# A change to a kernel

A Trainium2 kernel in raw Bass. Each change is traced through the code before it is run; then its result is given, and at the end why.

## The inputs

From the reference program:

~~~python
D_MODEL = 1024
BATCH = 1
SEQ = 1024
DEPTH = 1
N_Q_HEADS = 16
N_KV_HEADS = 4
HEAD_DIM = 64
ROT_DIM = HEAD_DIM // 4
ROPE_THETA = 500000.0
WINDOW = 128
BLOCK = 128
CONV_DIM = D_MODEL
CONV_WIDTH = 31
D_FF = 4 * D_MODEL
N_BRANCH = 2
EPS = 1e-6
Q_W = N_Q_HEADS * HEAD_DIM
KV_W = N_KV_HEADS * HEAD_DIM
GATE_W = N_BRANCH * D_MODEL
IN_W = Q_W + 2 * KV_W + 2 * CONV_DIM + GATE_W
kernel_name = "hybrid_swa_sink_conformer_conv_gated_block"
_drawn_inputs = setup_inputs
def setup_inputs(seed: int = 0) -> dict:
    key = jax.random.key(seed)
    ks = jax.random.split(key, 20)
    f32 = jnp.float32
    n = lambda k, shape, scale: jax.random.normal(k, shape, f32) * scale
    L = DEPTH
    return {
        "x": n(ks[0], (BATCH, SEQ, D_MODEL), 1.0),
        "norm1_g": 1.0 + n(ks[1], (L, D_MODEL), 0.02),
        "w_in": n(ks[2], (L, D_MODEL, IN_W), D_MODEL ** -0.5),
        "gate_b": n(ks[3], (L, GATE_W), 0.02),
        "q_norm_g": 1.0 + n(ks[4], (L, HEAD_DIM), 0.02),
        "k_norm_g": 1.0 + n(ks[5], (L, HEAD_DIM), 0.02),
        "sinks": n(ks[6], (L, N_Q_HEADS), 0.5),
        "w_attn_out": n(ks[7], (L, Q_W, D_MODEL), Q_W ** -0.5),
        "conv_w": n(ks[8], (L, CONV_WIDTH, CONV_DIM), CONV_WIDTH ** -0.5),
        "conv_b": n(ks[9], (L, CONV_DIM), 0.02),
        "conv_norm_g": 1.0 + n(ks[10], (L, CONV_DIM), 0.02),
        "conv_norm_b": n(ks[11], (L, CONV_DIM), 0.02),
        "w_conv_out": n(ks[12], (L, CONV_DIM, D_MODEL), CONV_DIM ** -0.5),
        "w_out": n(ks[13], (L, D_MODEL, D_MODEL), D_MODEL ** -0.5),
        "norm2_g": 1.0 + n(ks[14], (L, D_MODEL), 0.02),
        "w_up": n(ks[15], (L, D_MODEL, D_FF), D_MODEL ** -0.5),
        "w_down": n(ks[16], (L, D_FF, D_MODEL), D_FF ** -0.5),
    }
def setup_inputs(seed=0):
    import zlib
    import numpy as np
    out = dict(_drawn_inputs(seed))
    spreads = {}
    factors = {'norm1_g': 6.23,
     'gate_b': 8.0,
     'q_norm_g': 8.0,
     'k_norm_g': 8.0,
     'sinks': 200.0,
     'conv_b': 15.528,
     'conv_norm_g': 79.833,
     'conv_norm_b': 76.433,
     'norm2_g': 8.784}
    for name, (base, spread) in spreads.items():
        noise = np.random.default_rng([zlib.crc32(name.encode()), seed]).standard_normal(out[name].shape)
        drawn = base * np.exp(spread * noise) if base else spread * noise
        out[name] = __import__('jax').numpy.asarray(drawn.astype(out[name].dtype))
    for name, factor in factors.items():
        out[name] = (out[name] * factor).astype(out[name].dtype)
    return out
~~~

## The kernel

This version passes the check below. Parts that the changes do not touch are left out, as marked.

~~~python
from contextlib import ExitStack
import numpy as np
import concourse.bass as bass
from concourse import mybir
F32 = mybir.dt.float32
F32R = mybir.dt.float32r
ALU = mybir.AluOpType
ACT = mybir.ActivationFunctionType
AX = mybir.AxisListType
P = 128
D = 1024
S = 1024
KC = D // P
TT = S // P
HN = 512
N_Q, N_KV, HD = 16, 4, 64
GRP = N_Q // N_KV
ROT = HD // 4
HALF = ROT // 2
# ... lines 20 to 22 left out
TAPS = 31
PAD = TAPS - 1
# ... lines 25 to 30 left out
SLOTS = 4
# ... lines 32 to 39 left out
T_MID = N_QKV
# ... lines 41 to 47 left out
NG = TT * N_KV
# ... lines 49 to 55 left out
CSTEPS = 2 * TAPS
# ... lines 57 to 65 left out
N_VEC = 56
class Count:
    def __init__(self, engine, sem):
        self.engine, self.sem, self.n = engine, sem, 0
    def add(self, instruction):
# ... lines 71 to 73 left out
    def wait(self, n=None):
# ... lines 75 to 79 left out
def hybrid_block(nc, x, norm1_g, w_in, gate_b, q_norm_g, k_norm_g, sinks, w_attn_out, conv_w, conv_b,
                 conv_norm_g, conv_norm_b, w_conv_out, w_out, norm2_g, w_up, w_down, cos_t, sin_t, out):
    x_tiles = x[0].rearrange("(t p) d -> t p d", p=P)
    out_tiles = out[0].rearrange("(t p) d -> t p d", p=P)
    base = 16896
    KB = 1024
    with ExitStack() as ctx:
        def sb(name, kb, shape, dt=F32):
            return nc.alloc_sbuf_tensor_at(name, shape, dt, offset=base + int(kb * KB))
        def sem(name):
            return ctx.enter_context(nc.semaphore(name))
# ... lines 91 to 96 left out
        x_tok = sb("x_tok", 64, [P, TT, D])
        q_tok = sb("q_tok", 64, [P, TT, Q_W])
        o_raw = sb("o_raw", 64, [P, TT, KC, P])
        o_lo = sb("o_lo", 64, [P, TT, KC, P], F32R)
        y = sb("y", 64, [P, KC, S])
        c_lo = sb("c_lo", 64, [P, KC, S], F32R)
        x2 = sb("x2", 64, [P, TT, D])
        kv_tok = sb("kv_tok", 96, [P, TT, 2 * KV_W])
        cos_sb = sb("cos_sb", 112, [P, TT, HALF])
        sin_sb = sb("sin_sb", 112.25, [P, TT, HALF])
        gq = sb("gq", 112.5, [P, HD])
        gk = sb("gk", 112.75, [P, HD])
        ga = sb("ga", 96, [P, KC, S])
        c_hi = sb("c_hi", 96, [P, KC, S], F32R)
        xr = sb("xr", 96, [P, TT, D])
# ... lines 112 to 117 left out
        w_hi = [sb(f"w_hi{i}", 128 + 8 * i, [P, D], F32R) for i in range(SLOTS)]
        w_raw = [sb(f"w_raw{i}", 132 + 8 * i, [P, D]) for i in range(SLOTS)]
        w_lo = [sb(f"w_lo{i}", 132 + 8 * i, [P, D], F32R) for i in range(SLOTS)]
        junk = sb("junk", 160, [P, D])
        cw_rows = sb("cw_rows", 164, [32, D])
        vec_rows = sb("vec_rows", 168, [N_VEC, P])
        k_t = sb("k_t", 160, [P, 2, S])
        v_sb = sb("v_sb", 168, [P, TT, KV_W])
        squares = sb("squares", 184, [P, 4, HN])
        rope_tmp = [sb(f"rope_tmp{i}", 192 + 2 * i, [P, TT, 8, HALF]) for i in range(4)]
        head_ss = sb("head_ss", 200, [P, TT, 8])
        head_rs = sb("head_rs", 200.25, [P, TT, 8])
        probs = [sb(f"probs{i}", 184 + 4 * i, [P, GRP, 2 * P]) for i in range(2)]
        pt = [sb(f"pt{i}", 192 + 4 * i, [P, 2, HN]) for i in range(2)]
        q_t = [sb(f"q_t{i}", 200 + 2 * i, [P, HN]) for i in range(2)]
        mask = sb("mask", 204, [P, 2 * P])
        o_hi = sb("o_hi", 160, [P, TT, KC, P], F32R)
        gb = sb("gb", 160, [P, KC, S])
# ... lines 136 to 143 left out
        diag = sb("diag", 196, [P, TT, P])
# ... lines 145 to 148 left out
        mean_w = sb("mean_w", (small + 512) / KB, [P, P])
        vec = sb("vec", (small + 1024) / KB, [P, N_VEC])
        cw = sb("cw", (small + 1248) / KB, [P, KC, 32])
        sink = sb("sink", (small + 2272) / KB, [P, N_Q])
        stat = sb("stat", (small + 2336) / KB, [P, 48])
        y_dram = nc.dram_tensor("y_spilled", (KC, P, S), F32).ap()
        ma_dram = nc.dram_tensor("ma_spilled", (KC, P, S), F32).ap()
        def glu_of(c):
            return glu_early[c] if c < EARLY else glu_late
        def y_of(c):
            return y_early[c] if c < EARLY else y_late[c % 2]
        ps = ctx.enter_context(nc.psum_tensor("ps", [P, 8, HN], F32))
# ... lines 161 to 167 stand in the diff
        s_seen = sem("weights_seen")
        s_hi = sem("weights_hi_split")
        s_split = sem("weights_split")
        s_begun = sem("tiles_begun")
# ... lines 172 to 177 stand in the diff
        s_xd = sem("x_diagonals")
        s_xT = sem("x_transposed")
        s_hhi = sem("h_hi_ready")
        s_h = sem("h_ready")
        s_qkvp = sem("qkv_partial")
        s_qkvs = sem("qkv_summed")
        s_sq = sem("head_squares")
        s_ss = sem("head_squares_summed")
        s_ms = sem("head_mean_square")
# ... lines 187 to 193 left out
        s_sc = sem("scores")
# ... lines 195 to 209 left out
        s_cg = sem("conv_gate")
# ... lines 211 to 219 left out
        s_gb = sem("gate_b_ready")
# ... lines 221 to 233 left out
        s_mb = sem("y_conv_read")
        s_ms2 = sem("merged")
        s_mhi = sem("m_hi_ready")
        s_m = sem("m_ready")
        s_x2in = sem("x_reloaded")
        s_xa = sem("residual_added")
        s_op = sem("out_partial")
        s_os = sem("out_summed")
# ... lines 242 to 259 left out
        def row_tile(w, k0, c0):
            return w[bass.ds(k0, 2 * P), bass.ds(c0, HN)].rearrange("(k p) n -> p k n", p=P)
        @block.sync
        def _(sp):
            def load(n, slot, src, wait=True):
                if wait:
                    sp.wait_ge(s_begun, n - SLOTS + 2)
                k = src.shape[1]
                sp.dma_start(w_raw[slot][:, :].rearrange("p (k n) -> p k n", k=k), src).then_inc(s_landed[slot], 16)
            for t in range(TT):
# ... lines 270 to 275 stand in the diff
            for i, (kind, f) in enumerate(MIDDLE):
                n = T_MID + i
                if n == T_GB + 3 or n == T_GB + 4:
                    sp.wait_ge(s_begun, T_GB + 1)
                    for c in range(KC - 1) if n == T_GB + 3 else [KC - 1]:
                        sp.wait_ge(s_sp[c], 16)
                        sp.dma_start(y[:, c, :], y_dram[c]).then_inc(s_yin[c], 16)
                w, c0 = {"g": (w_in, COL_G), "a": (w_in, COL_A), "A": (w_in, COL_GATE), "B": (w_in, COL_GATE2),
                         "Y": (w_attn_out, 0)}[kind]
                load(n, n % SLOTS, column_tile(w[0], c0 + f * P))
            for f in range(N_YB):
                n = T_YB + f
                if f == 3:
                    sp.wait_ge(s_begun, T_YB + 1)
                    sp.wait_ge(s_masp, 16 * KC)
                    for c in range(KC):
                        sp.dma_start(ma[:, c, :], ma_dram[c]).then_inc(s_mal, 16)
                load(n, n % SLOTS, column_tile(w_conv_out[0], f * P))
            for j in range(N_OUT):
                n = T_OUT + j
                if j == 3:
                    sp.wait_ge(s_begun, T_OUT + 1)
                    for t in range(TT):
                        sp.dma_start(xr[:, t, :], x_tiles[t]).then_inc(s_x2in, 16)
                load(n, n % SLOTS, row_tile(w_out[0], 2 * P * (j % 4), (j // 4) * HN))
            for s in range(2):
                load(T_MLP + s, s, column_tile(w_up[0], s * P))
            with sp.Fori(0, NFG - 1) as g:
                for s in range(2):
                    load(T_MLP + 2 + 4 * g + s, 2 + s, column_tile(w_up[0], (2 * g + 2 + s) * P))
                for s in range(2):
                    load(T_MLP + 4 + 4 * g + s, s, row_tile(w_down[0], g * FFG, s * HN))
            for s in range(2):
                load(N_TILES - 2 + s, 2 + s, row_tile(w_down[0], FF - FFG, s * HN))
            for t in range(TT):
                sp.wait_ge(s_ds, 16 * (NFG - 1) + 8 + t + 1)
                sp.dma_start(out_tiles[t], x2[:, t, :]).then_inc(s_out, 16)
            sp.wait_ge(s_out, 16 * TT)
        @block.gpsimd
        def _(pool):
            pool.memset(cw_rows[:, :], 0.0).then_inc(s_cwzero, 1)
            pool.memset(ident[:, :], 0.0).then_inc(s_ident, 1)
            pool.memset(mean_w[:, :], 1.0 / D).then_inc(s_ident, 1)
            pool.memset(mask[:, :], 0.0).then_inc(s_ident, 1)
            pool.wait_ge(s_ident, 3)
            pool.affine_select(out=ident[:, :], in_=ident[:, :], compare_op=ALU.not_equal, fill=1.0,
                               base=0, pattern=[[-1, P]], channel_multiplier=1).then_inc(s_ident, 1)
            pool.affine_select(out=mask[:, 0:P], in_=mask[:, 0:P], compare_op=ALU.is_gt, fill=NEG,
                               base=0, pattern=[[1, P]], channel_multiplier=-1).then_inc(s_ident, 1)
            pool.affine_select(out=mask[:, P:2 * P], in_=mask[:, P:2 * P], compare_op=ALU.is_ge, fill=NEG,
                               base=0, pattern=[[-1, P]], channel_multiplier=1).then_inc(s_ident, 1)
            def split(i, s):
# ... lines 328 to 330 left out
                pool.wait_ge(s_hi, SLOTS * i + s + 1)
                pool.tensor_tensor(w_lo[s][:, :], w_raw[s][:, :], w_hi[s][:, :].bitcast(F32),
                                   ALU.subtract).then_inc(s_split, 1)
            with pool.Fori(0, N_TILES // SLOTS) as i:
                for s in range(SLOTS):
                    split(i, s)
        @block.tensor
        def _(pe):
            def column_product(n, slot, b, rhs_hi, rhs_lo, ks=range(KC)):
                pe.wait_ge(s_split, n + 1)
                wh = w_hi[slot][:, :].rearrange("p (k m) -> p k m", k=KC)
                wl = w_lo[slot][:, :].rearrange("p (k m) -> p k m", k=KC)
                for k in ks:
                    first, last = k == 0, k == KC - 1
                    for h in range(2):
                        o = ps[:, b + h, :]
                        mm = pe.matmul(o, wh[:, k, :], rhs_hi(k, h), start=first, stop=False)
                        if first and h == 0:
                            mm.then_inc(s_begun, 1)
                        pe.matmul(o, wh[:, k, :], rhs_lo(k, h), start=False, stop=False)
                    for h in range(2):
                        o = ps[:, b + h, :]
                        mm = pe.matmul(o, wl[:, k, :], rhs_hi(k, h), start=False, stop=last)
                return mm
            def row_product(b, lhs_hi, lhs_lo, slot, begins):
                wh = w_hi[slot][:, :].rearrange("p (k n) -> p k n", k=2)
                wl = w_lo[slot][:, :].rearrange("p (k n) -> p k n", k=2)
                for k in range(2):
                    mm = pe.matmul(ps[:, b, :], lhs_hi(k), wh[:, k, :], start=k == 0, stop=False)
                    if begins and k == 0:
                        mm.then_inc(s_begun, 1)
                    pe.matmul(ps[:, b, :], lhs_hi(k), wl[:, k, :], start=False, stop=False)
                    mm = pe.matmul(ps[:, b, :], lhs_lo(k), wh[:, k, :], start=False, stop=k == 1)
                return mm
# ... lines 365 to 371 stand in the diff
            mm.then_inc(s_tab, 1)
            def transposed(src, half, c, i, free, done, ready):
# ... lines 374 to 379 stand in the diff
                    mm = pe.matmul(ps[:, b, j * P:(j + 1) * P], src[:, 4 * half + j, c * P:(c + 1) * P],
                                   diag[:, 4 * half + j, :], start=True, stop=True)
                mm.then_inc(done, 1)
            def h_transposes(half):
                for c in range(KC):
                    transposed(x_tok, half, c, half * KC + c, s_h, s_xT, s_xd)
            h_transposes(0)
            j = 0
            for g in range(3):
                for kp in range(4):
                    pe.wait_ge(s_split, 4 * g + kp + 1)
                    for t in range(TT):
# ... lines 392 to 398 left out
                        mm = row_product(t, lambda k: h_hi[:, 2 * kp + k, t * P:(t + 1) * P],
                                         lambda k: h_lo[:, 2 * kp + k, t * P:(t + 1) * P], kp, t == 0)
                        mm.then_inc(s_qkvp, 1)
                        j += 1
            read_by = {"g": s_cs, "a": s_glu, "A": s_gas, "Y": s_ma, "B": s_gb}
            signals = {"g": s_cg, "a": s_ca, "A": s_ga, "Y": s_ya, "B": s_gbl}
            def middle_tile(i, part=None):
                kind, f = MIDDLE[i]
                rhs = (o_rhs(o_hi), o_rhs(o_lo)) if kind == "Y" else (halves(h_hi), halves(h_lo))
                b = bank_pair(kind, f)
                before = [e for e in range(i) if bank_pair(*MIDDLE[e]) == b]
                if part in (None, 0) and before:
                    k, e = MIDDLE[before[-1]]
                    pe.wait_ge(read_by[k], e + 1)
                ks = range(KC) if part is None else range(2 * part, 2 * part + 2)
                mm = column_product(T_MID + i, (T_MID + i) % SLOTS, b, *rhs, ks)
                if part in (None, 3):
                    mm.then_inc(signals[kind], 1)
            o_rhs = lambda o: (lambda k, h: o[:, 4 * h:4 * h + 4, k, :])
            def q_unit(u):
# ... lines 419 to 421 left out
                for j in range(GRP):
                    c0 = (p * GRP + j) * P
                    mm = pe.transpose(ps[:, 3, j * P:(j + 1) * P], q_tok[:, b, c0:c0 + P], ident[:, :])
                mm.then_inc(s_qT, 1)
            def scores(G):
                b, kv = G // N_KV, G % N_KV
                p, s = kv // 2, kv % 2
                r = slice(64 * s, 64 * s + 64)
                pe.wait_ge(s_qTr, G // 2 + 1)
                if G:
                    pe.wait_ge(s_mx, G)
                else:
                    pe.wait_ge(s_glu, 1)
                keys = slice(max(b - 1, 0) * P, (b + 1) * P)
                lo = P if b == 0 else 0
                for j in range(GRP):
                    c0 = (j % 2) * 256
                    mm = pe.matmul(ps[:, 4 + j // 2, c0 + lo:c0 + 256], q_t[(G // 2) % 2][r, j * P:(j + 1) * P],
                                   k_t[r, p, keys], start=True, stop=True)
                mm.then_inc(s_sc, 1)
            def turn_probs(G):
# ... lines 443 to 445 left out
                for hf in range(1 if G < N_KV else 0, 2):
                    for j in range(GRP):
                        mm = pe.transpose(ps[:, 6 + hf, j * P:(j + 1) * P],
                                          probs[G % 2][:, j, hf * P:(hf + 1) * P], ident[:, :])
                mm.then_inc(s_pT, 1)
            def mix_values(G):
# ... lines 452 to 454 left out
                    pe.wait_ge(s_oe, G)
                else:
                    pe.wait_ge(s_v, 1)
                hs = [1] if b == 0 else [0, 1]
                for hf in hs:
                    mm = pe.matmul(ps[:, 2, :], v_sb[:, b - 1 + hf, kv // 2 * P:(kv // 2 + 1) * P], pt[G % 2][:, hf, :],
                                   start=hf == hs[0], stop=hf == 1)
                mm.then_inc(s_pv, 1)
            pe.wait_ge(s_qkvs, 88 + 2)
# ... lines 464 to 482 stand in the diff
                        q_unit((G + 1) // 2 + 1)
                for q in range(quarters_done(G - 1) if G else 0, quarters_done(G)):
                    middle_tile(N_COVER + q // 4, q % 4)
                if 2 <= G:
                    mix_values(G - 2)
                if 1 <= G <= NG:
                    turn_probs(G - 1)
            pe.wait_ge(s_mx, NG)
            pe.wait_ge(s_pTr, NG)
            pe.wait_ge(s_oe, NG)
            for i in range(N_COVER + N_ATT, len(MIDDLE) - KC):
                if MIDDLE[i] == ("Y", 0):
                    pe.wait_ge(s_o, TT)
                middle_tile(i)
            def channel_sum(b, src, ready, count, done):
                pe.wait_ge(ready, count)
                for h in range(2):
                    mm = pe.matmul(ps[:, b + h, :], mean_w[:, :], src[:, h * HN:(h + 1) * HN], start=True, stop=True)
                mm.then_inc(done, 1)
            for f in range(KC):
                middle_tile(len(MIDDLE) - KC + f)
                if f == 1:
                    channel_sum(0, y_sum, s_ysum, 1, s_mean)
                if f == 3:
                    channel_sum(2, y_sum, s_ysu, KC - 1, s_vsum)
            def eight_tiles(first_tile, rhs_hi, rhs_lo, done, free):
                with pe.Fori(0, 2) as i:
                    for s in range(SLOTS):
# ... lines 511 to 524 stand in the diff
                        if j >= 8:
                            pe.wait_ge(s_os, j - 7)
                        mm = row_product(t, lambda k: m_hi[:, 2 * kp + k, t * P:(t + 1) * P],
                                         lambda k: m_lo[:, 2 * kp + k, t * P:(t + 1) * P], kp, t == 0)
                        mm.then_inc(s_op, 1)
            for half in range(2):
                for c in range(KC):
                    transposed(x2, half, c, half * KC + c, s_hn, s_x2T, s_x2d)
            pe.wait_ge(s_hn, 2 * KC)
            def up(g, n, slot0):
                for s in range(2):
                    if not (isinstance(g, int) and g == 0):
                        pe.wait_ge(s_relu, 2 * g + s - 1)
                    mm = column_product(n + s, slot0 + s, 2 * s, halves(hn_hi), halves(hn_lo))
                    mm.then_inc(s_up, 1)
            def down(g, parity, n, slot0):
                pe.wait_ge(s_a, 2 * g + 2)
                for s in range(2):
                    pe.wait_ge(s_split, n + s + 1)
                    for t in range(TT):
                        if not (isinstance(g, int) and g == 0 and s == 0 and t < 4):
                            pe.wait_ge(s_ds, 16 * g + 8 * s + t - 3)
                        mm = row_product(4 + t % 4, lambda k: a_hi[parity][:, k, t * P:(t + 1) * P],
                                         lambda k: a_lo[parity][:, k, t * P:(t + 1) * P], slot0 + s, t == 0)
                        mm.then_inc(s_dn, 1)
            up(0, T_MLP, 0)
            up(1, T_MLP + 2, 2)
            down(0, 0, T_MLP + 4, 0)
            with pe.Fori(0, (NFG - 2) // 2) as i:
                for par in range(2):
                    g = 2 * i + par + 1
                    up(g + 1, T_MLP + 2 + 4 * g, 2)
                    down(g, (par + 1) % 2, T_MLP + 4 + 4 * g, 0)
# ... lines 558 to 591 stand in the diff
                    if i0 + th:
                        act.wait_ge(s_ss, i0 + th)
                    act.activation(squares[:, :, 0:heads * HD], tok[:, 4 * th:4 * th + 4, c0:c0 + heads * HD],
                                   ACT.Square).then_inc(s_sq, 1)
            def head_root(i, heads):
                act.wait_ge(s_ms, i + 1)
                act.activation(head_rs[:, :, 0:heads], head_ss[:, :, 0:heads], ACT.Sqrt).then_inc(s_rt, 1)
            head_squares(q_tok, 0, 8, 24, 0)
            head_root(0, 8)
            head_squares(q_tok, HN, 8, 32 + 24, 2)
# ... lines 602 to 604 left out
            act.activation(v_sb[:, :, :], kv_tok[:, :, KV_W:2 * KV_W], ACT.Copy).then_inc(s_v, 1)
            def conv_gate(c):
                act.wait_ge(s_cg, c + 1)
                if c > EARLY:
                    act.wait_ge(s_cv, CSTEPS * c)
                act.activation(glu_of(c)[:, PAD:PAD + S], bank(0, 2), ACT.Sigmoid).then_inc(s_cs, 1)
            def store_gate_a(f):
                act.wait_ge(s_ga, f + 1)
                act.activation(ga[:, f, :], bank(bank_pair("A", f), 2), ACT.Sigmoid, bias=vec[:, V_GA + f:V_GA + f + 1]).then_inc(s_gas, 1)
            def store_gate_b(f):
# ... lines 615 to 621 stand in the diff
            def q_store(u):
                act.wait_ge(s_qT, u + 1)
                if u >= 2:
                    act.wait_ge(s_sc, 2 * (u - 1))
                act.activation(q_t[u % 2][:, :], ps[:, 3, :], ACT.Copy).then_inc(s_qTr, 1)
            def exps(G):
                b, kv = G // N_KV, G % N_KV
                i = G % 2
                lo = P if b == 0 else 0
                act.wait_ge(s_mx, G + 1)
                for j in range(GRP):
                    pr = probs[i][:, j, lo:]
                    act.activation(pr, pr, ACT.Exp, bias=stat[:, 4 * i + j:4 * i + j + 1],
                                   accum_out=stat[:, 8 + 4 * i + j:9 + 4 * i + j])
                act.activation(stat[:, 16 + 4 * i:20 + 4 * i], stat[:, 16 + 4 * i:20 + 4 * i], ACT.Exp).then_inc(s_exp, 1)
            def normalise(G):
                i, lo = G % 2, P if G < N_KV else 0
                act.wait_ge(s_rl, G + 1)
                for j in range(GRP):
                    pr = probs[i][:, j, lo:]
                    ins = act.activation(pr, pr, ACT.Copy, scale=stat[:, 8 + 4 * i + j:9 + 4 * i + j])
                ins.then_inc(s_pn, 1)
            def store_o(G):
# ... lines 645 to 647 left out
                for r in range(2):
                    src = ps[r0:r0 + 64, 2, :].rearrange("p (jj s n) -> p jj s n", jj=2, s=2)[:, :, r, :]
                    ins = act.activation(o_raw[64 * r:64 * r + 64, b, 2 * kv:2 * kv + 2, :], src, ACT.Copy)
                ins.then_inc(s_oe, 1)
            def pt_store(G):
                lo = 1 if G < N_KV else 0
                act.wait_ge(s_pT, G + 1)
                if G >= 2:
                    act.wait_ge(s_pv, G - 1)
# ... lines 657 to 662 stand in the diff
                if G == group_after(3):
                    act.wait_ge(s_v, 1)
                    store_gate_a(0)
                if 1 <= G <= NG:
                    normalise(G - 1)
                if G < NG:
                    if G % 4 == 2 and G + 2 < NG:
                        q_store((G + 2) // 2)
                    if G % 4 == 3 and G + 1 < NG:
# ... lines 672 to 684 left out
            for t in range(TT):
# ... lines 686 to 688 left out
            conv_gate(EARLY)
            for kind, f in MIDDLE[N_COVER + N_ATT:-KC]:
                if kind == "g":
                    if f > EARLY:
                        spill_y(f - 1)
                    conv_gate(f)
# ... lines 695 to 713 left out
            act.activation(ln_rs[:, :], ln_rs[:, :], ACT.Sqrt).then_inc(s_std, 1)
# ... lines 715 to 719 left out
            for c in range(KC):
# ... lines 721 to 723 left out
                act.activation(sig[c % 2][:, :], y[:, c, :], ACT.Sigmoid,
                               bias=vec[:, V_CNB + c:V_CNB + c + 1]).then_inc(s_sw, 1)
# ... lines 726 to 733 left out
            for f in range(KC):
                act.wait_ge(s_ms2, f + 1)
                act.activation(m_hi[:, f, :], gb[:, f, :], ACT.Copy).then_inc(s_mhi, 1)
            for half in range(2):
                for t in range(4 * half, 4 * half + 4):
                    act.wait_ge(s_os, 32 + 24 + t + 1)
                    if t:
                        act.wait_ge(s_x2ss, t)
                    row_squares(x2, t, stat[:, t:t + 1], s_x2ss, junk2)
                act.wait_ge(s_x2ms, half + 1)
                act.activation(stat[:, 8 + 4 * half:12 + 4 * half], stat[:, 4 * half:4 * half + 4],
                               ACT.Sqrt).then_inc(s_x2rt, 1)
            for i in range(2 * KC):
                half, c = i // KC, i % KC
                act.wait_ge(s_x2T, i + 1)
                act.activation(hn_hi[:, c, half * HN:(half + 1) * HN], ps[:, 4 * half + c % 4, :], ACT.Copy,
                               scale=vec[:, V_N2 + c:V_N2 + c + 1]).then_inc(s_hnhi, 1)
            def hidden(g, par, first):
                for s in range(2):
# ... lines 753 to 755 left out
                    act.activation(relu_t[s][:, :], bank(2 * s, 2), ACT.Relu).then_inc(s_relu, 1)
# ... lines 757 to 759 left out
                    act.activation(a_hi[par][:, s, :], relu_sq[s][:, :], ACT.Copy).then_inc(s_ahi, 1)
            hidden(0, 0, True)
            hidden(1, 1, False)
            with act.Fori(1, NFG // 2) as i:
                for par in range(2):
                    hidden(2 * i + par, par, False)
        @block.vector
        def _(dve):
            mine = Count(dve, s_dve)
# ... lines 769 to 778 stand in the diff
                dve.tensor_scalar(stat[:, a:b], stat[:, a:b], 1.0 / D, EPS, ALU.mult, ALU.add).then_inc(ms, 1)
                dve.wait_ge(root, half + 1)
                step(dve.reciprocal(stat[:, 8 + a:8 + b], stat[:, 8 + a:8 + b]))
                for t in range(a, b):
                    dve.tensor_scalar(diag[:, t, :], ident[:, :], stat[:, 8 + t:9 + t], None, ALU.mult).then_inc(done, 1)
            def lo_part(i, dst, scale, hi, hi_sem, done):
                half, c = i // KC, i % KC
                cols = slice(half * HN, (half + 1) * HN)
# ... lines 787 to 796 stand in the diff
                if g < 2:
                    dst = q_tok[:, t, g * HN:(g + 1) * HN].rearrange("x (j s d) -> x s j d", j=GRP, s=2)
                    src = src.rearrange("x (s j d) -> x s j d", j=GRP, s=2)
                dve.wait_ge(s_qkvp, j + 1)
                if kp == 0:
                    dve.tensor_copy(dst, src).then_inc(s_qkvs, 1)
                else:
                    dve.wait_ge(s_qkvs, j - 7)
                    dve.tensor_tensor(dst, src, dst, ALU.add).then_inc(s_qkvs, 1)
            def head_steps(i, tok, c0, heads, gain):
                v = tok[:, :, c0:c0 + heads * HD].rearrange("p t (h d) -> p t h d", d=HD)
                rs = head_rs[:, :, 0:heads]
                def sums():
                    for th in range(2):
                        dve.wait_ge(s_sq, 2 * i + th + 1)
                        sq = squares[:, :, 0:heads * HD].rearrange("p t (h d) -> p t h d", d=HD)
                        ins = dve.tensor_reduce(head_ss[:, 4 * th:4 * th + 4, 0:heads], sq, AX.X, ALU.add)
                        ins.then_inc(s_ss, 1)
                    dve.wait_ge(s_ss, 2 * i + 2)
                    dve.tensor_scalar(head_ss[:, :, 0:heads], head_ss[:, :, 0:heads], 1.0 / HD, EPS,
                                      ALU.mult, ALU.add).then_inc(s_ms, 1)
                def norm():
                    dve.wait_ge(s_rt, i + 1)
                    step(dve.reciprocal(rs, rs))
                    for t in range(TT):
                        ins = dve.tensor_tensor(v[:, t], v[:, t], rs[:, t].unsqueeze(2).broadcast_to([P, heads, HD]), ALU.mult)
                    step(ins)
                def gains():
                    for t in range(TT):
                        ins = dve.tensor_tensor(v[:, t], v[:, t], gain[:, :].unsqueeze(1).broadcast_to([P, heads, HD]), ALU.mult)
                    step(ins)
                def rotate():
                    t1, t2 = v[:, :, :, 0:HALF], v[:, :, :, HALF:ROT]
                    cos, sin = (a[:, :, :].unsqueeze(2).broadcast_to([P, TT, heads, HALF]) for a in (cos_sb, sin_sb))
                    r = [x[:, :, 0:heads, :] for x in rope_tmp]
                    dve.tensor_tensor(r[0], t1, cos, ALU.mult)
                    dve.tensor_tensor(r[1], t2, sin, ALU.mult)
                    dve.tensor_tensor(r[2], t2, cos, ALU.mult)
                    step(dve.tensor_tensor(r[3], t1, sin, ALU.mult))
                    dve.tensor_tensor(t1, r[0], r[1], ALU.subtract)
                    dve.tensor_tensor(t2, r[2], r[3], ALU.add).then_inc(s_qk, 1)
                return [sums, norm, gains, rotate]
            q_steps = [head_steps(g, q_tok, g * HN, 8, gq) for g in range(2)]
            k_steps = head_steps(2, kv_tok, 0, N_KV, gk)
            for g in range(3):
                pieces = [[], q_steps[0], q_steps[1]][g]
                for kp in range(4):
                    for t in range(TT):
                        if g == 0 and kp == 0 and t == 4:
                            for i in range(KC, 2 * KC):
                                lo_part(i, h_lo, V_N1, h_hi, s_hhi, s_h)
                        qkv_sum(32 * g + 8 * kp + t)
                    if pieces:
                        pieces[kp]()
            for piece in k_steps:
                piece()
            def make_glu(c):
# ... lines 854 to 856 left out
                dve.tensor_tensor(g, bank(bank_pair("a", c), 2), g, ALU.mult).then_inc(s_glu, 1)
            def conv_steps(c, first, last):
                g, y_c = glu_of(c), y_of(c)
                for o in range(first, min(last, CSTEPS)):
                    j, c0 = o // 2, o % 2 * HN
                    acc, src = y_c[:, c0:c0 + HN], g[:, c0 + j:c0 + j + HN]
# ... lines 863 to 866 left out
                    if j == 0:
                        ins = dve.tensor_scalar(acc, src, cw[:, c, 0:1], vec[:, V_CB + c:V_CB + c + 1], ALU.mult, ALU.add)
                    else:
                        dve.wait_ge(s_cv, CSTEPS * c + o - 1)
                        ins = dve.scalar_tensor_tensor(out=acc, in0=src, scalar=cw[:, c, j:j + 1], in1=acc,
                                                       op0=ALU.mult, op1=ALU.add)
                    ins.then_inc(s_cv, 1)
            dve.memset(glu_early[0][:, 0:PAD], 0.0)
            step(dve.memset(glu_early[1][:, 0:PAD], 0.0))
            make_glu(0)
            def mask_scores(G):
# ... lines 878 to 882 left out
                for j in range(GRP):
                    c0 = (j % 2) * 256
                    ins = dve.tensor_tensor_reduce(probs[i][:, j, lo:], ps[:, 4 + j // 2, c0 + lo:c0 + 256], mask[:, lo:],
                                                   HD ** -0.5, NEG, ALU.add, ALU.max, stat[:, 24 + 4 * i + j:25 + 4 * i + j])
                step(ins)
                neg = stat[:, 4 * i:4 * i + 4]
                sinks_neg = stat[:, 32 + GRP * kv:36 + GRP * kv]
                step(dve.scalar_tensor_tensor(out=neg, in0=stat[:, 24 + 4 * i:28 + 4 * i], scalar=-1.0, in1=sinks_neg,
                                              op0=ALU.mult, op1=ALU.min))
                dve.tensor_tensor(stat[:, 16 + 4 * i:20 + 4 * i], neg, sinks_neg, ALU.subtract).then_inc(s_mx, 1)
            def invert_totals(G):
                i = G % 2
                total = stat[:, 8 + 4 * i:12 + 4 * i]
                dve.wait_ge(s_exp, G + 1)
                step(dve.tensor_tensor(total, total, stat[:, 16 + 4 * i:20 + 4 * i], ALU.add))
# ... lines 898 to 913 left out
            step(dve.memset(glu_late[:, 0:PAD], 0.0))
            for t in range(TT):
# ... lines 916 to 918 left out
            def merge_attention(f):
                dve.wait_ge(s_gas, f + 1)
                dve.wait_ge(s_ya, f + 1)
                dve.tensor_tensor(ga[:, f, :], bank(bank_pair("Y", f), 2), ga[:, f, :], ALU.mult).then_inc(s_ma, 1)
# ... lines 923 to 932 left out
            for c in range(KC):
                dve.wait_ge(s_yin[c], 16)
                if c == 1:
                    ins = dve.tensor_tensor(y_sum[:, :], y[:, 0, :], y[:, 1, :], ALU.add)
                if c >= 2:
                    ins = dve.tensor_tensor(y_sum[:, :], y_sum[:, :], y[:, c, :], ALU.add)
                if 1 <= c < KC - 1:
                    step(ins)
            ins.then_inc(s_ysum, 1)
            dve.wait_ge(s_mean, 1)
            def add_squares(c):
# ... lines 944 to 946 left out
                dve.tensor_tensor(y_sum[:, :], y_sum[:, :], sq_y[c % 2][:, :], ALU.add).then_inc(s_ysu, 1)
            for c in range(KC):
                dve.tensor_tensor(y[:, c, :], y[:, c, :], bank(0, 2), ALU.subtract).then_inc(s_yc, 1)
# ... lines 950 to 954 left out
            dve.tensor_scalar(ln_rs[:, :], bank(2, 2), EPS, None, ALU.add).then_inc(s_var, 1)
            dve.wait_ge(s_std, 1)
            step(dve.reciprocal(ln_rs[:, :], ln_rs[:, :]))
            def scale_row(c):
                dve.scalar_tensor_tensor(out=y[:, c, :], in0=y[:, c, :], scalar=vec[:, V_CG + c:V_CG + c + 1],
                                         in1=ln_rs[:, :], op0=ALU.mult, op1=ALU.mult).then_inc(s_z, 1)
# ... lines 961 to 964 left out
            scale_row(1)
            for c in range(KC):
                dve.wait_ge(s_sw, c + 1)
                dve.scalar_tensor_tensor(out=y[:, c, :], in0=y[:, c, :], scalar=vec[:, V_CNB + c:V_CNB + c + 1],
                                         in1=sig[c % 2][:, :], op0=ALU.add, op1=ALU.mult).then_inc(s_c, 1)
                if c + 2 < KC:
                    scale_row(c + 2)
                if c:
                    c_low(c - 1)
# ... lines 974 to 980 stand in the diff
                dve.tensor_tensor(gb[:, f, :], gb[:, f, :], ma[:, f, :], ALU.add).then_inc(s_ms2, 1)
                dve.wait_ge(s_mhi, f + 1)
                dve.tensor_tensor(m_lo[:, f, :], gb[:, f, :], m_hi[:, f, :].bitcast(F32), ALU.subtract).then_inc(s_m, 1)
            for j in range(64):
# ... lines 985 to 1001 stand in the diff
                        dve.tensor_tensor(dst, dst, xr[:, u, g * HN:(g + 1) * HN], ALU.add).then_inc(s_xa, 1)
            for half in range(2):
                row_norm(half, s_x2ss, s_x2ms, s_x2rt, s_x2d)
            for i in range(2 * KC):
                lo_part(i, hn_lo, V_N2, hn_hi, s_hnhi, s_hn)
            def hidden(g, par, first):
                for s in range(2):
                    dve.wait_ge(s_relu, 2 * g + s + 1)
                    if not first:
                        dve.wait_ge(s_a, 2 * g + s - 1)
                    dve.tensor_tensor(relu_sq[s][:, :], relu_t[s][:, :], relu_t[s][:, :], ALU.mult).then_inc(s_rsq, 1)
# ... lines 1013 to 1015 left out
            def residual(g):
                for j in range(16):
                    s, t = j // 8, j % 8
                    dst = x2[:, t, s * HN:(s + 1) * HN]
# ... lines 1020 to 1022 left out
                    dve.tensor_tensor(dst, ps[:, 4 + t % 4, :], dst, ALU.add).then_inc(s_ds, 1)
# ... lines 1024 to 1032 left out
INPUTS = ["x", "norm1_g", "w_in", "gate_b", "q_norm_g", "k_norm_g", "sinks", "w_attn_out", "conv_w", "conv_b",
          "conv_norm_g", "conv_norm_b", "w_conv_out", "w_out", "norm2_g", "w_up", "w_down"]
def kernel(**inputs):
# ... lines 1036 to 1039 left out
    cos_t, sin_t = rope_tables()
    named = [(n, np.ascontiguousarray(inputs[n])) for n in INPUTS] + [("cos_t", cos_t), ("sin_t", sin_t)]
# ... lines 1042 to 1047 left out
~~~

## The check

Each version is built for the chip and then run in the instruction-level simulator with its race detector on. The run must end, and the outputs must be finite and agree with the reference within bounds. A version can fail by a data race, a semaphore race, a deadlock, NaN or inf, wrong values, a read of memory that it has not written, or a refusal by the build. The simulator fills memory that was never written with NaN and refuses most reads of bytes that still belong to an earlier tile.

## Change 1, to the kernel above

~~~diff
--- before.py
+++ after.py
@@ -161,7 +161,8 @@
         def bank(b, n=1):
             return ps[:, b:b + n, :].rearrange("p b n -> p (b n)")
         s_x = [sem(f"x_landed{t}") for t in range(TT)]
-        s_const = sem("constants_landed")
+        s_const = sem("channel_tables_landed")
+        s_small = sem("small_inputs_landed")
         s_cwzero = sem("conv_taps_zeroed")
         s_ident = sem("identity_built")
         s_landed = [sem(f"weights_landed{i}") for i in range(SLOTS)]
@@ -172,6 +173,7 @@
         s_dve = sem("vector_steps")
         s_tab = sem("tables_transposed")
         s_tabr = sem("tables_ready")
+        s_warm = sem("root_table_loaded")
         s_xss = sem("x_squares_summed")
         s_xms = sem("x_mean_square")
         s_xrt = sem("x_root")
@@ -270,6 +272,11 @@
                 if t == TT // 2:
                     load(0, 0, row_tile(w_in[0], 0, 0), wait=False)
                 sp.dma_start(x_tok[:, t, :], x_tiles[t]).then_inc(s_x[t], 16)
+            sp.dma_start(gq[:, :], q_norm_g.partition_broadcast(P)).then_inc(s_small, 16)
+            sp.dma_start(gk[:, :], k_norm_g.partition_broadcast(P)).then_inc(s_small, 16)
+            sp.dma_start(sink[:, :], sinks.partition_broadcast(P)).then_inc(s_small, 16)
+            sp.dma_start(cos_sb[:, :, :], cos_t.rearrange("(t p) h -> p t h", p=P)).then_inc(s_small, 16)
+            sp.dma_start(sin_sb[:, :, :], sin_t.rearrange("(t p) h -> p t h", p=P)).then_inc(s_small, 16)
             for g, c0 in enumerate((0, HN, Q_W)):
                 for kp in range(0 if g else 1, 4):
                     load(4 * g + kp, kp, row_tile(w_in[0], 2 * P * kp, c0), wait=g > 0)
@@ -365,7 +372,7 @@
             def halves(a):
                 return lambda k, h: a[:, k, h * HN:(h + 1) * HN]
             pe.wait_ge(s_ident, 4)
-            pe.wait_ge(s_const, 16 * 12)
+            pe.wait_ge(s_const, 16 * 7)
             pe.transpose(ps[:, 7, 0:N_VEC], vec_rows[:, :], ident[0:N_VEC, 0:N_VEC])
             for c in range(KC):
                 mm = pe.transpose(ps[:, 6, 32 * c:32 * c + 32], cw_rows[:, c * P:(c + 1) * P], ident[0:32, 0:32])
@@ -374,6 +381,8 @@
                 b = 4 * half + c % 4
                 if c >= 4:
                     pe.wait_ge(free, i - 3)
+                elif i == KC + 2:
+                    pe.wait_ge(s_tabr, 2)
                 if c == 0:
                     pe.wait_ge(ready, 4 * half + 4)
                 for j in range(4):
@@ -464,19 +473,24 @@
             middle_tile(0)
             pe.wait_ge(s_qkvs, 88 + 6)
             middle_tile(1)
-            middle_tile(2)
             pe.wait_ge(s_qk, 3)
             for i, b in enumerate((6, 7, 2, 3)):
                 for t in range(4):
                     mm = pe.transpose(ps[:, b, t * P:(t + 1) * P],
                                       kv_tok[:, 4 * (i % 2) + t, i // 2 * P:(i // 2 + 1) * P], ident[:, :])
                 mm.then_inc(s_kT, 1)
+            middle_tile(2, 0)
+            middle_tile(2, 1)
             pe.wait_ge(s_kTr, 4)
             q_unit(0)
+            middle_tile(2, 2)
             q_unit(1)
+            scores(0)
+            middle_tile(2, 3)
             for G in range(NG + 2):
                 if G < NG:
-                    scores(G)
+                    if G:
+                        scores(G)
                     if G % 4 == 2 and G + 2 < NG:
                         q_unit((G + 2) // 2)
                     if G % 4 == 3 and G + 1 < NG:
@@ -511,14 +525,16 @@
                         f = SLOTS * i + s
                         if s >= 2:
                             pe.wait_ge(free, f - 1)
-                        mm = column_product(first_tile + f, s, 2 * (s % 2), rhs_hi, rhs_lo)
+                        mm = column_product(first_tile + f, s, 2 * s, rhs_hi, rhs_lo)
                         mm.then_inc(done, 1)
-                    pe.wait_ge(free, SLOTS * i + SLOTS)
+                    pe.wait_ge(free, SLOTS * i + 2)
+            pe.wait_ge(s_gb, KC)
             pe.wait_ge(s_clo, KC)
             eight_tiles(T_YB, halves(c_hi), halves(c_lo), s_yb, s_mb)
-            pe.wait_ge(s_m, KC)
             for g in range(2):
                 for kp in range(SLOTS):
+                    if g == 0:
+                        pe.wait_ge(s_m, 2 * kp + 2)
                     pe.wait_ge(s_split, T_OUT + SLOTS * g + kp + 1)
                     for t in range(TT):
                         j = 32 * g + kp * TT + t
@@ -558,34 +574,41 @@
             down(NFG - 1, 1, N_TILES - 2, 2)
         @block.scalar
         def _(act):
+            act.wait_ge(s_cwzero, 1)
+            act.dma_start(cw_rows[0:TAPS, :], conv_w[0]).then_inc(s_const, 16)
             for r, v in ((V_N1, norm1_g[0]), (V_GA, gate_b[0]), (V_CB, conv_b[0]),
                          (V_CG, conv_norm_g[0]), (V_CNB, conv_norm_b[0]), (V_N2, norm2_g[0])):
                 n = v.shape[0] // P
                 act.dma_start(vec_rows[r:r + n, :], v.rearrange("(r c) -> r c", c=P)).then_inc(s_const, 16)
-            act.wait_ge(s_cwzero, 1)
-            act.dma_start(cw_rows[0:TAPS, :], conv_w[0]).then_inc(s_const, 16)
-            act.dma_start(gq[:, :], q_norm_g.partition_broadcast(P)).then_inc(s_const, 16)
-            act.dma_start(gk[:, :], k_norm_g.partition_broadcast(P)).then_inc(s_const, 16)
-            act.dma_start(sink[:, :], sinks.partition_broadcast(P)).then_inc(s_const, 16)
-            act.dma_start(cos_sb[:, :, :], cos_t.rearrange("(t p) h -> p t h", p=P)).then_inc(s_const, 16)
-            act.dma_start(sin_sb[:, :, :], sin_t.rearrange("(t p) h -> p t h", p=P)).then_inc(s_const, 16)
+            act.wait_ge(s_ident, 2)
+            act.activation(stat[:, 16:17], mean_w[:, 0:1], ACT.Sqrt).then_inc(s_warm, 1)
             def row_squares(src, t, ss, done, trash=junk):
                 act.activation(trash[:, :], src[:, t, :], ACT.Square, accum_out=ss).then_inc(done, 1)
-            for half in range(2):
-                for t in range(4 * half, 4 * half + 4):
-                    act.wait_ge(s_x[t], 16)
-                    if t:
-                        act.wait_ge(s_xss, t)
-                    row_squares(x_tok, t, stat[:, t:t + 1], s_xss)
+            def x_squares(t):
+                act.wait_ge(s_x[t], 16)
+                if t:
+                    act.wait_ge(s_xss, t)
+                row_squares(x_tok, t, stat[:, t:t + 1], s_xss)
+            def x_root(half):
                 act.wait_ge(s_xms, half + 1)
                 act.activation(stat[:, 8 + 4 * half:12 + 4 * half], stat[:, 4 * half:4 * half + 4],
                                ACT.Sqrt).then_inc(s_xrt, 1)
-            act.wait_ge(s_tabr, 2)
-            for i in range(2 * KC):
+            def h_high(i):
                 half, c = i // KC, i % KC
                 act.wait_ge(s_xT, i + 1)
                 act.activation(h_hi[:, c, half * HN:(half + 1) * HN], ps[:, 4 * half + c % 4, :], ACT.Copy,
                                scale=vec[:, V_N1 + c:V_N1 + c + 1]).then_inc(s_hhi, 1)
+            for t in range(4):
+                x_squares(t)
+            x_root(0)
+            act.wait_ge(s_tabr, 2)
+            for t in range(4, TT):
+                h_high(2 * (t - 4))
+                h_high(2 * (t - 4) + 1)
+                x_squares(t)
+            x_root(1)
+            for i in range(KC, 2 * KC):
+                h_high(i)
             def head_squares(tok, c0, heads, summed, i0):
                 for th in range(2):
                     act.wait_ge(s_qkvs, summed + 4 * th + 4)
@@ -615,7 +638,6 @@
                 act.wait_ge(s_gbl, f + 1)
                 act.activation(gb[:, f, :], bank(bank_pair("B", f), 2), ACT.Sigmoid, bias=vec[:, V_GB + f:V_GB + f + 1]).then_inc(s_gb, 1)
             conv_gate(0)
-            conv_gate(1)
             for i, b in enumerate((6, 7, 2, 3)):
                 act.wait_ge(s_kT, i + 1)
                 act.activation(k_t[:, i // 2, (i % 2) * HN:(i % 2 + 1) * HN], ps[:, b, :], ACT.Copy).then_inc(s_kTr, 1)
@@ -657,6 +679,7 @@
                 act.activation(pt[G % 2][:, lo:, :], ps[:, 6 + lo:8, :], ACT.Copy).then_inc(s_pTr, 1)
             q_store(0)
             q_store(1)
+            conv_gate(1)
             for G in range(NG + 2):
                 if G == group_after(1):
                     conv_gate(2)
@@ -769,10 +792,6 @@
             def step(instruction):
                 mine.add(instruction)
                 mine.wait()
-            dve.wait_ge(s_tab, 1)
-            dve.tensor_copy(vec[:, :], ps[:, 7, 0:N_VEC]).then_inc(s_tabr, 1)
-            dve.tensor_copy(cw[:, :, :], ps[:, 6, 0:256].rearrange("p (c j) -> p c j", c=KC)).then_inc(s_tabr, 1)
-            step(dve.tensor_scalar(stat[:, 32:48], sink[:, :], -1.0, None, ALU.mult))
             def row_norm(half, summed, ms, root, done):
                 a, b = 4 * half, 4 * half + 4
                 dve.wait_ge(summed, b)
@@ -787,10 +806,15 @@
                 dve.wait_ge(hi_sem, i + 1)
                 dve.scalar_tensor_tensor(out=dst[:, c, cols], in0=ps[:, 4 * half + c % 4, :], scalar=vec[:, scale + c:scale + c + 1],
                                          in1=hi[:, c, cols].bitcast(F32), op0=ALU.mult, op1=ALU.subtract).then_inc(done, 1)
-            for half in range(2):
-                row_norm(half, s_xss, s_xms, s_xrt, s_xd)
+            row_norm(0, s_xss, s_xms, s_xrt, s_xd)
+            dve.wait_ge(s_tab, 1)
+            dve.tensor_copy(vec[:, :], ps[:, 7, 0:N_VEC]).then_inc(s_tabr, 1)
+            dve.tensor_copy(cw[:, :, :], ps[:, 6, 0:256].rearrange("p (c j) -> p c j", c=KC)).then_inc(s_tabr, 1)
             for i in range(KC):
                 lo_part(i, h_lo, V_N1, h_hi, s_hhi, s_h)
+            row_norm(1, s_xss, s_xms, s_xrt, s_xd)
+            dve.wait_ge(s_small, 16 * 5)
+            step(dve.tensor_scalar(stat[:, 32:48], sink[:, :], -1.0, None, ALU.mult))
             def qkv_sum(j):
                 g, kp, t = j // 32, j // 8 % 4, j % 8
                 dst, src = kv_tok[:, t, :], ps[:, t, :]
@@ -974,7 +998,7 @@
             c_low(KC - 1)
             for f in range(KC):
                 dve.wait_ge(s_yb, f + 1)
-                dve.tensor_tensor(gb[:, f, :], bank(2 * (f % 2), 2), gb[:, f, :], ALU.mult).then_inc(s_mb, 1)
+                dve.tensor_tensor(gb[:, f, :], bank(2 * (f % 4), 2), gb[:, f, :], ALU.mult).then_inc(s_mb, 1)
                 dve.wait_ge(s_mb, f + 1)
                 if f == 0:
                     dve.wait_ge(s_mal, 16 * KC)
@@ -985,17 +1009,19 @@
                 g, kp, t = j // 32, j // 8 % 4, j % TT
                 dst = x2[:, t, g * HN:(g + 1) * HN]
                 dve.wait_ge(s_op, j + 1)
-                if kp == 0:
+                if g == 0 and kp == 0:
                     dve.tensor_copy(dst, ps[:, t, :]).then_inc(s_os, 1)
                     continue
-                if kp == 3:
-                    dve.wait_ge(s_xa, TT * g + t + 1)
+                if g == 1 and kp == 0:
+                    dve.tensor_tensor(dst, ps[:, t, :], xr[:, t, g * HN:(g + 1) * HN], ALU.add).then_inc(s_os, 1)
+                    continue
+                if g == 0 and kp == 3:
+                    dve.wait_ge(s_xa, t + 1)
                 else:
                     dve.wait_ge(s_os, j - 7)
                 dve.tensor_tensor(dst, ps[:, t, :], dst, ALU.add).then_inc(s_os, 1)
-                if kp == 2 and t == TT - 1:
-                    if g == 0:
-                        dve.wait_ge(s_x2in, 16 * TT)
+                if g == 0 and kp == 2 and t == TT - 1:
+                    dve.wait_ge(s_x2in, 16 * TT)
                     for u in range(TT):
                         dst = x2[:, u, g * HN:(g + 1) * HN]
                         dve.wait_ge(s_os, j - 7 + u + 1)
~~~

### Trace

1. The hunks in order:
 - Semaphores: `s_const` is renamed, and `s_small` and `s_warm` are added.
 - SP takes over five small loads (gq, gk, sink, cos, sin) on `s_small`.
 - PE waits `s_const` for 16*7.
 - `transposed` gains a wait on `s_tabr` at `i == KC + 2` (banks 6 and 7).
 - PE attention prologue: `middle_tile(2)` is cut into quarters, and `scores(0)` is moved up.
 - `eight_tiles` uses banks `2 * s` and ends each trip on `SLOTS * i + 2`; there is a new `s_gb` wait, and `s_m` is awaited per kp.
 - ACT: constants are reordered, a Sqrt warm-up writes stat column 16, and squares and `h_high` interleave.
 - ACT: `conv_gate(1)` moves after `q_store(1)`.
 - DVE: table copies and the sink step move behind `row_norm(0)` and `row_norm(1)`.
 - DVE: merge reads bank `2 * (f % 4)`.
 - DVE: the residual for g=1 is fused into kp 0.

2. Constant loads. ACT issues one conv_w DMA and six vec_rows DMAs, all on `s_const`: 7 × 16 = 112, which is the PE wait. The five others give `s_small` 80, and `dve.wait_ge(s_small, 16 * 5)` precedes the sink step and every `qkv_sum`. gq, gk, cos and sin are read by DVE after that. Both totals are full counts. Closed.

3. Warm-up. `act.wait_ge(s_ident, 2)` precedes a read of mean_w[:, 0:1]. Pool's first two increments are the ident and mean_w memsets, and its queue is FIFO, so the value 2 covers mean_w. It writes stat 16, which DVE overwrites far later, after consuming later ACT signals. Nothing waits on `s_warm`; none is needed. Closed.

4. DVE start. Before, the first DVE line was `dve.wait_ge(s_tab, 1)`. PE raises `s_tab` after `pe.wait_ge(s_ident, 4)`, and the fourth increment is the affine_select that puts the ones in ident. Now `row_norm(0, ...)` comes first. It runs `dve.tensor_scalar(diag[:, t, :], ident[:, :], ...)` for t = 0..3. Question: what orders this read of ident after Pool's affine_select?
 - Its waits are `summed` (s_xss ≥ 4) and `root` (s_xrt ≥ 1), both from ACT, plus its own steps.
 - ACT has waited on s_cwzero ≥ 1, s_ident ≥ 2, s_x[0..3] ≥ 16 and s_xms ≥ 1.
 - s_ident ≥ 2 covers the two memsets, not the select. The select runs after Pool's own `wait_ge(s_ident, 3)` and raises the count to 4.
 - SP's x loads have no wait on Pool; `load(0, ..., wait=False)` has none either.
 - PE enters this chain nowhere: x squares need no transpose.
 The printed lines between the block's start and `row_norm(0)` are all in the diff or definitions, apart from helpers not called. So Pool's write of ident and DVE's read of it have no chain. In time Pool would probably be first, but the order rests on no semaphore. The Trainium skill's architecture overview says engines run in parallel and synchronise only through semaphores. This is an unordered pair on SBUF.

5. Rest of the first phase: is there a cycle? ACT: squares 0..3, root 0, wait s_tabr 2, then h_high(0), h_high(1), x_squares(4), and so on to h_high(7), x_squares(7). DVE: row_norm(0), s_tab, two copies, lo_part 0..7, row_norm(1). PE: tables, then h_transposes(0); c=0 waits s_xd 4 (given by row_norm(0)), c=4 waits s_h 1, c=7 waits s_h 4. h_high(7) needs s_xT 8, hence s_h 4, which lo_part 0..3 give after s_hhi 4. It advances. Row_norm(1) needs s_xss 8, raised after h_high(7). No cycle.

6. Banks 6 and 7 for the table transposes: half 0 uses banks 0 to 3; half 1 at c=2 waits s_tabr 2 before bank 6, and bank 7 follows on PE. For the x2 call the value is already reached. Closed.

7. Merge banks. Trip i=0: f=0..3 on banks 0, 2, 4, 6; trip end waits s_mb ≥ 2, so f=4 and f=5 reuse banks 0 and 2 after f=0 and f=1 were read. f=6 (s=2) waits s_mb ≥ 5, past the 3 it needs; f=7 waits 6, past 4. DVE uses 2 * (f % 4), which matches. Trip i=1 ends with s_mb ≥ 6. After that, f=6 on banks 4-5 and f=7 on banks 6-7 may be unread.

8. Next on PE comes the out-projection. At g=0, kp=0 the waits are s_m ≥ 2 and s_split ≥ T_OUT + 1. Formerly s_m ≥ KC meant that all eight merges had been read; that wait is gone. For t=0..7, j=0..7, so `if j >= 8` gives no wait, and `row_product(t, ...)` writes bank t with `start`. Question: does something make t=4 wait for DVE's read of bank 4 at f=6, which raises s_mb to 7?
 - s_m ≥ 2 speaks of f=0 and f=1; s_mb ≥ 6 speaks of f=0..5.
 - s_split for T_OUT follows a load gated on s_begun, raised by first matmuls of earlier tiles, not by DVE reads.
 - s_m ≥ 4 at kp=1 comes after banks 4 to 7 have been overwritten.
 So banks 4-7 at t=4..7 are written with nothing ordering DVE's `bank(2 * (f % 4), 2)` for f=6 and f=7. For f=7, s_yb 8 fires at the end of PE's own product, and only four to seven row products separate PE from banks 4 to 7, while DVE must first finish f=5 and f=6 with their ACT handshake if it lags. The Trainium skill's PSUM page says that a PE write and a VectorE access on one bank and quadrant at once raise a collision error and return wrong data. A second unordered pair.

9. Residual. g=0: kp 2 at t=7 waits s_x2in, adds xr, raises s_xa to 8; kp 3 waits s_xa t+1. g=1, kp 0 adds xr directly, after s_x2in was awaited; later kp wait s_os j-7. x2 writes over c_lo start after s_op, thus after the PE reads. Closed.

10. Attention prologue. `scores(0)` still takes the s_qTr and s_glu waits, once; the loop skips G=0. `conv_gate(1)` waits s_cg 2 after q_store(1), whose s_qT 2 precedes on PE if middle order is as printed; the full MIDDLE list is left out. Nothing printed shows a cycle.

11. Forecast. Two pairs lack an order: ident between Pool's affine_select and DVE's diag, and PSUM banks 4 to 7 between PE's first out products and DVE's merges 6 and 7. The first is met early and is present on every schedule as a missing chain. No deadlock, space or operand fault was found. A data race is to be expected.

Verdict before the run: it fails with a data race (chance of passing: 5 in 100).

### Result

The version failed with a data race.

~~~text
RaceCondition: Single-core race (core 0)
READ(ident_129) without proper synchronization with prior op WRITE(ident_129) which is Pool instruction #10, but this READ is only synchronized with Pool instructions through #7.
Prior Instruction I-401 :  PL TensorScalarAffineSelect out=[dt.float32@ident_129_set:[[128, 128], [1, 128]]] in=[R[Pool_val_1065353216_402], dt.float32@ident_129_set:[[128, 128], [1, 128]]] base=0 pattern=[[-1, 128]] channel_multiplier=1 compare_op=AluOpType.not_equal fill_value=nan  update:S[identity_built]++1
Current Instruction I-6686 : DVE TensorScalarPtr wait:S[vector_steps]>=1 out=[dt.float32@diag_124_set:[[1024, 128], [1, 128]]] in=[dt.float32@ident_129_set:[[128, 128], [1, 128]], dt.float32@stat_134_set+8:[[48, 128], [1, 1]]] op0=AluOpType.mult reverse0=False op1=AluOpType.bypass reverse1=False apply_transpose=False is_tensor_scalar_addr=False is_scalar_tensor_tensor=False is_tensor_tensor_scan=False negate_second_output=False  update:S[x_diagonals]++1
~~~

## Trying a fix

Step 4 found this race: Pool instruction #10 is the `affine_select` into `ident_129`, the fourth `s_ident` increment; DVE's diag read I-6686 is synchronised only through #7. `row_norm(0)` needs its own wait. Step 8's missing bank order is mended too, with `s_mb` 7 and 8.

~~~diff
--- before.py
+++ after.py
@@ -541,4 +541,6 @@
                         if j >= 8:
                             pe.wait_ge(s_os, j - 7)
+                        elif j in (4, 6):
+                            pe.wait_ge(s_mb, 5 + j // 2)
                         mm = row_product(t, lambda k: m_hi[:, 2 * kp + k, t * P:(t + 1) * P],
                                          lambda k: m_lo[:, 2 * kp + k, t * P:(t + 1) * P], kp, t == 0)
@@ -807,4 +809,5 @@
                 dve.scalar_tensor_tensor(out=dst[:, c, cols], in0=ps[:, 4 * half + c % 4, :], scalar=vec[:, scale + c:scale + c + 1],
                                          in1=hi[:, c, cols].bitcast(F32), op0=ALU.mult, op1=ALU.subtract).then_inc(done, 1)
+            dve.wait_ge(s_ident, 4)
             row_norm(0, s_xss, s_xms, s_xrt, s_xd)
             dve.wait_ge(s_tab, 1)
~~~

Count 4 on `s_ident` orders DVE after the select. In the out-projection, `s_mb` 7 frees banks 4 and 5 at t=4, and 8 frees banks 6 and 7 at t=6. Both counts are reached without any out-projection result, so no cycle appears. The remaining risk is a further fault that rests on left-out lines, such as where `ma`, `m_hi` and `m_lo` lie, or the bank pairs of the attention prologue. Chance of passing: 83 in 100.

The patched version passed the check.

The pass bears out the `s_ident` repair, which cures the reported race. The `s_mb` hunk closes a gap visible in the printed lines, but no run tested it alone; the patched version was not run on a chip. PE now waits at t=4 and t=6 of the first out-projection pass for the last two merges. No further place to mend shows in the printed lines.

## Why change 1 failed

The deciding rule is on the Trainium skill's architecture page: engines run in parallel and synchronise only through semaphores. Before the change, DVE's first line, `dve.wait_ge(s_tab, 1)`, carried PE's `pe.wait_ge(s_ident, 4)` to the diag reads.

A chip is exposed too: a late select would leave zeros in `diag`. No run on a chip is shown.

The trace in hindsight. The forecast of a data race was right, by the real cause. Step 4 decided the reported failure, and it holds. Step 8 holds as well, by the printed waits.

The first run stopped before it could show step 8's pair, PE's output products at t=4 to 7 against the merges of f=6 and f=7. No run showed that race by itself. The patched version closes it and passed.

Step 4's remark that Pool would probably be first is a guess about time. Step 10 rests on the left-out `MIDDLE`; the passing run agrees with its finding of no cycle.

To carry over. When a call is moved ahead of a wait on its engine, or a wait before it is dropped or lowered, list every buffer it reads or writes. Check that the remaining waits reach the last writer of each, not just an earlier memset of the same buffer, and the last readers of what it overwrites.
